# A change to a kernel

A Trainium2 kernel in Tile. Each change is traced through the code before it is run; then its result is given, and at the end why.

## The inputs

From the reference program:

~~~python
D_MODEL = 1024
BATCH = 1
SEQ = 1024
DEPTH = 2
GRID_W = 64
CTX_LEN = 256
N_HEADS_A = 4
DH_A = 64
DV_A = 2 * DH_A
WIDTH_A = N_HEADS_A * DV_A
N_HEADS_B = 4
DK_B = 64
DV_B = 64
WIDTH_BK = N_HEADS_B * DK_B
WIDTH_B = N_HEADS_B * DV_B
FN_GROUPS = 4
FN_GROUP_DIM = 64
WIDTH_C = FN_GROUPS * FN_GROUP_DIM
MIX_WIDTH = WIDTH_A + WIDTH_B + WIDTH_C
PROJ_SIZES = (WIDTH_A, WIDTH_A, WIDTH_A, WIDTH_BK, WIDTH_BK, WIDTH_BK, WIDTH_B, WIDTH_B, WIDTH_C)
PROJ_WIDTH = 3 * WIDTH_A + 3 * WIDTH_BK + 2 * WIDTH_B + WIDTH_C
D_FF = 2816
CONV_W = 3
Q_BLOCK = 128
CHUNK = 64
ROPE_BASE = 10000.0
EPS = 1e-6
kernel_name = 'hybrid_diffattn_hgrn2_fnet_convffn_dit'
_drawn_inputs = setup_inputs
def setup_inputs(seed: int = 0) -> dict:
    key = jax.random.key(seed)
    ks = jax.random.split(key, 20)
    f32 = jnp.float32
    def nrm(k, shape, s):
        return s * jax.random.normal(k, shape, f32)
    return {
        'x': nrm(ks[0], (BATCH, SEQ, D_MODEL), 1.0),
        'c': nrm(ks[1], (BATCH, D_MODEL), 1.0),
        'ctx': nrm(ks[2], (BATCH, CTX_LEN, D_MODEL), 1.0),
        'c_ctx': nrm(ks[3], (D_MODEL,), 1.0),
        'w_ada': nrm(ks[4], (DEPTH, D_MODEL, 6 * D_MODEL), 0.5 * D_MODEL ** -0.5),
        'b_ada': nrm(ks[5], (DEPTH, 6 * D_MODEL), 0.02),
        'norm1_w': 1.0 + nrm(ks[6], (DEPTH, D_MODEL), 0.05),
        'norm2_w': 1.0 + nrm(ks[7], (DEPTH, D_MODEL), 0.05),
        'w_in': nrm(ks[8], (DEPTH, D_MODEL, PROJ_WIDTH), D_MODEL ** -0.5),
        'lam_qk': nrm(ks[9], (DEPTH, 4, DH_A), 0.1),
        'subln_w': 1.0 + nrm(ks[10], (DEPTH, DV_A), 0.05),
        'lb_param': nrm(ks[11], (DEPTH, 2, WIDTH_BK), 0.5),
        'hgrn_norm_w': 1.0 + nrm(ks[12], (DEPTH, DV_B), 0.05),
        'w_fnet': nrm(ks[13], (DEPTH, WIDTH_C, WIDTH_C), WIDTH_C ** -0.5),
        'w_out': nrm(ks[14], (DEPTH, MIX_WIDTH, D_MODEL), MIX_WIDTH ** -0.5),
        'w_up': nrm(ks[15], (DEPTH, D_MODEL, 2 * D_FF), D_MODEL ** -0.5),
        'conv_w': jnp.array([0.0, 1.0, 0.0], f32)[None, :, None] + nrm(ks[16], (DEPTH, CONV_W, 2 * D_FF), 0.2),
        'conv_b': nrm(ks[17], (DEPTH, 2 * D_FF), 0.02),
        'w_down': nrm(ks[18], (DEPTH, D_FF, D_MODEL), D_FF ** -0.5),
        'final_norm_w': 1.0 + nrm(ks[19], (D_MODEL,), 0.05),
    }
def setup_inputs(seed=0):
    import zlib
    import numpy as np
    out = dict(_drawn_inputs(seed))
    spreads = {}
    factors = {'norm1_w': 2.907,
     'lam_qk': 8.0,
     'subln_w': 4.249,
     'hgrn_norm_w': 8.0,
     'conv_b': 6.539,
     'norm2_w': 4.65}
    for name, (base, spread) in spreads.items():
        noise = np.random.default_rng([zlib.crc32(name.encode()), seed]).standard_normal(out[name].shape)
        drawn = base * np.exp(spread * noise) if base else spread * noise
        out[name] = __import__('jax').numpy.asarray(drawn.astype(out[name].dtype))
    for name, factor in factors.items():
        out[name] = (out[name] * factor).astype(out[name].dtype)
    return out
~~~

## The kernel

This version passes the check below. Parts that the changes do not touch are left out, as marked.

~~~python
import math
from contextlib import ExitStack
import concourse.bass as bass
import concourse.tile as tile
from concourse import mybir
from concourse._compat import with_exitstack
F32 = mybir.dt.float32
BF16 = mybir.dt.bfloat16
F32R = mybir.dt.float32r
AF = mybir.ActivationFunctionType
ALU = mybir.AluOpType
AX = mybir.AxisListType
PSUM = bass.MemoryType.PSUM
P = 128
D = 1024
KD = D // P
CTX = 256
LAT = 1024
T = CTX + LAT
DEPTH = 2
# ... lines 21 to 29 left out
NF = DFF // P
EPS = 1e-6
LAT_CH = [(256, 512), (768, 512)]
CTX_CH = [(0, 256)]
# ... lines 34 to 57 left out
def backbone(ctx: ExitStack, tc: tile.TileContext, xt, cvec, wada, wada0, win, winv, wout, wup, wdown, wfn,
             small, lam4, cst, rope, dft, chm, out, dbg=None):
    nc = tc.nc
    V, S, G, PE, DMA = nc.vector, nc.scalar, nc.gpsimd, nc.tensor, nc.sync
    cp = ctx.enter_context(tc.tile_pool(name="const", bufs=1))
    wp = ctx.enter_context(tc.tile_pool(name="w", bufs=3))
    dp = ctx.enter_context(tc.tile_pool(name="dram", bufs=1, space=bass.MemoryType.DRAM))
    cs = cp.tile([P, NCST], F32, name="cs")
    sm = cp.tile([P, NSM], F32, name="sm")
    DMA.dma_start(out=sm, in_=small)
    DMA.dma_start(out=cs, in_=cst)
# ... lines 69 to 82 left out
    xmd = [dp.tile([KD, P, T], F32, name=f"xmd{l}") for l in range(DEPTH)]
    actd = [dp.tile([NF, P, T], F32, name=f"actd{l}") for l in range(DEPTH)]
    csd = dp.tile([2, D], F32, name="csd")
    mod = [[cp.tile([P, 48], F32, name=f"mod{l}_{s}") for s in range(2)] for l in range(DEPTH)]
# ... lines 87 to 93 left out
    def modcol(l, s, part, k):
        return mod[l][s][:, part * 8 + k: part * 8 + k + 1]
    def load_w(src, n=1024):
        raw = wp.tile([P, 1024], F32, tag="wr", bufs=2, name="wr")
        DMA.dma_start(out=raw[:, :n], in_=src)
        hi = wp.tile([P, 1024], F32R, tag="wh", name="wh")
        S.copy(out=hi[:, :n], in_=raw[:, :n])
        lo = wp.tile([P, 1024], F32R, tag="wl", bufs=2, name="wl")
        G.tensor_tensor(out=lo[:, :n], in0=raw[:, :n], in1=hi[:, :n], op=ALU.subtract)
        return hi, lo
    def terms3(kw):
        first, second = [], []
        for w, c, h in kw:
# ... lines 107 to 123 stand in the diff
        for s in range(2):
            t = pool.tile([P, D], F32, tag=f"cb{s}", bufs=1, name="cb")
            DMA.dma_start(out=t, in_=cvec[s].partition_broadcast(P))
            silus.append(S.activation(out=t, in_=t, func=AF.Silu))
            DMA.dma_start(out=csd[s:s + 1], in_=t[0:1])
            cb.append(t)
        ct = pool.tile([P, KD, 2], F32, tag="ct", bufs=1, name="ct")
        silus.append(S.activation(out=ct, in_=sm[:, SM["c"]:SM["c"] + 16].rearrange("p (k s) -> p k s", s=2), func=AF.Silu))
# ... lines 132 to 136 left out
        ws, raws = [], []
        for i in range(4):
# ... lines 139 to 143 left out
            for j in range(2):
                raw = places[2 + j]
# ... lines 146 to 148 left out
        for i in range(4):
            n0 = i * 2
            for j in range(2):
                raw, n = raws[i * 2 + j], 8 + n0 + j
# ... lines 153 to 189 left out
        n0, n1 = tiles[0], tiles[-1] + 1
        for si in s:
# ... lines 192 to 196 left out
    def ada_halves(pool, l, conds, tiles):
        part = pool.tile([P, 2, 4, len(tiles)], F32, tag="part", name="part")
        for q in range(4):
            cb = pool.tile([P, 2, 256], F32, tag="kts", bufs=2, name="cq")
            for si in conds:
                DMA.dma_start(out=cb[:, si, :], in_=csd[si, q * 256:(q + 1) * 256].partition_broadcast(P))
            for i in range(0, len(tiles), 2):
                raw = pool.tile([P, 2, 256], F32, tag="kts", bufs=2, name="adaq")
                DMA.dma_start(out=raw, in_=wada[l, tiles[i]:tiles[i] + 2, :, q * 256:(q + 1) * 256].rearrange("i p k -> p i k"))
                for j in range(2):
                    for si in conds:
                        junk = pool.tile([P, NLEV, CH], F32, tag="mk", bufs=2, name="adaj")[:, 0:4, :]
                        V.scalar_tensor_tensor(out=junk.rearrange("p l t -> p (l t)"), in0=raw[:, j, :], scalar=1.0, in1=cb[:, si, :], op0=ALU.mult, op1=ALU.mult,
                                               accum_out=part[:, si, q, i + j:i + j + 1])
                yield
        n0, n1 = tiles[0], tiles[-1] + 1
        for si in conds:
            m = mod[l][si][:, n0:n1]
            V.tensor_tensor(out=m, in0=part[:, si, 0], in1=part[:, si, 1], op=ALU.add)
            for q in (2, 3):
                V.tensor_tensor(out=m, in0=m, in1=part[:, si, q], op=ALU.add)
            mod_bias(l, si, n0, n1)
# ... lines 219 to 224 left out
        V.tensor_tensor(out=mod[l][s][:, n0:n1], in0=mod[l][s][:, n0:n1], in1=sm[:, o + n0:o + n1], op=ALU.add)
    def mod_scale(l, s, which, k0=0, k1=KD):
        o = SM["n1" if which == 0 else "n2", l]
        part = 1 if which == 0 else 4
        V.scalar_tensor_tensor(out=scl[l][s][:, which * 8 + k0:which * 8 + k1], in0=mod[l][s][:, part * 8 + k0:part * 8 + k1],
                               scalar=1.0, in1=sm[:, o + k0:o + k1], op0=ALU.add, op1=ALU.mult)
    def ranges(with_ctx):
        return [(256, 1024, 0)] + ([(0, 256, 1)] if with_ctx else [])
    class Rstd:
        def __init__(self, acc, tmp):
            self.acc, self.tmp, self.seen, self.more = acc, tmp, set(), {}
        def add(self, x, t0, n, eng=None):
            r = slice(t0, t0 + n)
            if t0 in self.seen:
                sq = self.tmp(n)
                S.activation(out=sq[:, :n], in_=x[:, r], func=AF.Square)
                if eng is PE:
                    self.more.setdefault(t0, []).append(sq)
                    return
                (eng or V).tensor_tensor(out=self.acc[:, r], in0=self.acc[:, r], in1=sq[:, :n], op=ALU.add)
            else:
                self.seen.add(t0)
                S.activation(out=self.acc[:, r], in_=x[:, r], func=AF.Square)
        def finish(self, ps, t0, n):
            r = self.acc[:, t0:t0 + n]
            parts = [r] + self.more.get(t0, [])
            for i, a in enumerate(parts):
                PE.matmul(ps[:, :n], lhsT=ones, rhs=a[:, :n], start=(i == 0), stop=(i == len(parts) - 1))
            S.activation(out=r, in_=ps[:, :n], func=AF.Ln, scale=1.0 / D, bias=eps_t)
            S.activation(out=r, in_=r, func=AF.Exp, scale=-0.5)
    def four(name, side):
        es = ExitStack()
# ... lines 257 to 263 stand in the diff
                hh, hl = hs[k]
                t = tmp()[:, :n]
# ... lines 266 to 272 stand in the diff
                    S.activation(out=t, in_=t, func=AF.Identity, bias=bias)
                    S.copy(out=hh[:, r], in_=t)
                    G.tensor_tensor(out=hl[:, r], in0=t, in1=hh[:, r], op=ALU.subtract)
    def spill(ep, dst):
        def f(ps, t0, n):
            st = ep.tile([P, 512], F32, tag="st", name="st")
            S.copy(out=st[:, :n], in_=ps)
# ... lines 280 to 286 left out
    def opening(l, hs, ep, pops, ws, steps):
        nts = OPEN
        acc, done = {}, {}
        for ks, chunks in steps:
            for t0, n in chunks:
                for k in ks:
                    for (nt, isq), w in zip(nts, ws):
# ... lines 294 to 296 left out
                        if key not in acc:
                            acc[key], done[key] = pops[t0 >= CTX].tile([P, 512], F32, tag="o", name="o"), 0
                        for a, b in terms3([(w, k * P, hs[k])]):
                            PE.matmul(acc[key][:, :n], lhsT=a, rhs=b[:, t0:t0 + n], start=(done[key] == 0), stop=(done[key] == 3 * KD - 1))
                            done[key] += 1
                for nt, isq in nts:
                    if done.get((nt, t0)) == 3 * KD:
                        spill(ep, pj[l][0, isq])(acc[nt, t0][:, :n], t0, n)
    def mixers(l, hs, hpool, epool, ep, hside, oside):
        last = l == DEPTH - 1
# ... lines 307 to 322 stand in the diff
                    for k in range(4):
                        for wi, hi in ((0, 0), (0, 1), (1, 0)):
                            terms.append((wi, hs[i * 4 + k][hi], w[wi][:, k * 256:(k + 1) * 256]))
                terms.sort(key=lambda x: x[0])
                for i in range(0, T // P, 2):
                    ps = psg.tile([P, 2, 256], F32, tag="g", name="gv")
                    for z in range(2):
                        for m, (_, a, b) in enumerate(terms):
                            PE.matmul(ps[:, z, :], lhsT=a[:, (i + z) * P:(i + z + 1) * P], rhs=b, start=(m == 0), stop=(m == len(terms) - 1))
# ... lines 332 to 346 stand in the diff
                    for i in range(2):
                        gemm(WT[22 + i], qch, spill(ep, ud[l][i]), ada)
                    mark("hgrn1")
                    hgrn_pair(l, 1, gp, psx, gemm, gemm_v, both, qch)
                    mark("fill1")
                    gemm_v(0, ada)
                    head(2, ada)
                    for _ in ada:
                        pass
                zpools = [tc.tile_pool(name=f"za{l}", bufs=1, side=oside)]
# ... lines 357 to 366 left out
                def late(h):
# ... lines 368 to 372 left out
                    for isq in range(2):
                        for t0, n in ([] if isq and last else CTX_CH) + [(CTX + a, W) for a in range(0, LAT, W)]:
                            cs_ = slice(t0, t0 + n)
                            raw = rpp.tile([P, W], F32, tag="raw", bufs=nb, name="raw")
# ... lines 377 to 401 left out
                with tc.tile_pool(name=f"fnet{l}", bufs=1, side=oside) as fp:
# ... lines 403 to 411 left out
        zpools.append(tc.tile_pool(name=f"zb{l}", bufs=1, side=oside))
# ... lines 413 to 418 left out
        with tc.tile_pool(name=f"att{l}", bufs=2, side=hside) as ap, tc.tile_pool(name=f"psa{l}", bufs=2, space=PSUM) as pst, \
                tc.tile_pool(name=f"psb{l}", bufs=2, space=PSUM) as ptt, \
                tc.tile_pool(name=f"ropes{l}", bufs=1, side=hside) as rp:
            rps.append(rp)
            mark("att")
            early, over = attention(l, ap, zs, lambda h: zs.append(late(h)), pst, ptt)
# ... lines 425 to 427 left out
        with tc.issue_after(early.ins):
            ms = [load_merge(l, k, mtile(pool, tag), last) for k, pool, tag in places]
# ... lines 430 to 432 left out
        G.tensor_scalar(out=mp[:, 0, :n], in0=x[:, :n], scalar1=1.0, scalar2=None, op0=ALU.mult)
        G.tensor_tensor(out=mp[:, 1, :n], in0=x[:, :n], in1=mp[:, 0, :n], op=ALU.subtract)
        DMA.dma_start(out=mgd[l][k, :, :, t0:t0 + n].rearrange("i p t -> p i t"), in_=mp[:, :, :n].bitcast(F32))
    def merge_scaled(l, k, t0, n, ps, scale, pool, tag, bufs):
        mp = pool.tile([P, 2, 512], F32R, tag=tag, bufs=bufs, name="mp")
        S.activation(out=mp[:, 0, :n], in_=ps[:, :n], func=AF.Copy, scale=scale)
        V.scalar_tensor_tensor(out=mp[:, 1, :n], in0=ps[:, :n], scalar=scale, in1=mp[:, 0, :n], op0=ALU.mult, op1=ALU.subtract)
        DMA.dma_start(out=mgd[l][k, :, :, t0:t0 + n].rearrange("i p t -> p i t"), in_=mp[:, :, :n].bitcast(F32))
    def load_merge(l, k, m, last):
        for t0, n in LAT_CH + ([] if last else CTX_CH) if k == NH - 1 else [(CTX, LAT) if last else (0, T)]:
            DMA.dma_start(out=m[:, :, t0:t0 + n].bitcast(F32), in_=mgd[l][k, :, :, t0:t0 + n].rearrange("i p t -> p i t"))
        return k, (m[:, 0, :], m[:, 1, :])
# ... lines 445 to 483 stand in the diff
        S.activation(out=w[:, :n], in_=w[:, :n], func=AF.Exp, scale=-1.0)
        S.activation(out=w[:, :n], in_=w[:, :n], func=AF.Ln, bias=one_t)
        g = gp.tile([P, 512], F32, tag="g", bufs=2, name="g")
        V.scalar_tensor_tensor(out=g[:, :n], in0=ps, scalar=0.0, in1=w[:, :n], op0=ALU.min, op1=ALU.subtract)
# ... lines 488 to 490 left out
    def hgrn_pair(l, p, gp, psx, gemm, gemm_v, both, qch):
        last = l == DEPTH - 1
        NCK = T // CH
# ... lines 494 to 498 left out
        ds = gp.tile([P, 2, NCK, CH], F32, tag="ds", name="ds")
# ... lines 500 to 536 left out
        for t0, n in segs(both):
# ... lines 538 to 566 left out
        S.activation(out=dec, in_=tb, func=AF.Exp)
# ... lines 568 to 573 left out
        before = [{orders[d][i]: orders[d][i - 1] for i in range(1, NCK)} for d in range(2)]
        for t0, n in segs(qch):
# ... lines 576 to 592 left out
                    E = gp.tile([P, 2, SG], F32, tag="E", bufs=2, name="E")
# ... lines 594 to 661 left out
        DMA.dma_start(out=wf, in_=wfn[l])
        cm = fp.tile([P, 2, 2, P], F32, name="cm")
        DMA.dma_start(out=cm, in_=chm)
        for t0, L, s in ranges(with_ctx):
# ... lines 666 to 695 left out
                u2 = fp.tile([P, 3], F32, tag="u2", bufs=2, name="u2")
# ... lines 697 to 730 left out
        last = l == DEPTH - 1
        q0 = 256 if last else 0
        def prep(h):
            if len(zs) == h:
                more(h)
            zk, zq, zl = zs[h]
            vt = ap.tile([P, T // P, P], F32, tag="vt", name="vt")
            anchor[h] = DMA.dma_start(out=vt, in_=vd[l][h // 2, :, h % 2 * P:(h % 2 + 1) * P].rearrange("(g p) v -> p g v", p=P))
            oh = ap.tile([P, 10, P], F32, tag="oh", name="oh")
            st = ap.tile([P, 4, 10], F32, tag="st", name="st")
            heads[h] = {"zk": zk, "zq": zq, "zl": zl, "vt": vt, "oh": oh, "st": st}
# ... lines 742 to 800 left out
                w["at"] = ap.tile([P, 10, P], F32, tag="at", name="at")
# ... lines 802 to 808 left out
        def product(i):
            h, qs = work[i]
            w, hd = keep[i], heads[h]
            m, a = len(qs), qs[0]
            op = ptt.tile([P, 2, P], F32, tag="t", name="op")
            nb = w["nk"] // P
            for k in range(m):
                for j in range(nb):
                    heads["mm"] = PE.matmul(op[:, k, :], lhsT=w["at"][:, k * nb + j, :], rhs=hd["vt"][:, j, :], start=(j == 0), stop=(j == nb - 1))
            V.tensor_copy(out=hd["oh"][:, a:a + m, :], in_=op[:, :m, :])
            for qt in qs:
                jk = ap.tile([P, P], F32, tag="jk", name="jk")
                S.activation(out=jk, in_=hd["oh"][:, qt, :], func=AF.Square, accum_out=hd["st"][:, 2, qt:qt + 1])
# ... lines 822 to 858 left out
    class Blocks:
# ... lines 860 to 864 left out
        def room(self, pool):
            xt = [pool.tile([P, 512], F32R, tag=f"xt{i}", name="xt") for i in range(16)]
            hs = self.hs
# ... lines 868 to 870 left out
        def scaled(self, k, r, s):
            x = self.xs[k][:, r]
            V.scalar_tensor_tensor(out=x, in0=x, scalar=scl[self.l][s][:, 8 + k:9 + k], in1=self.rs[:, r], op0=ALU.mult, op1=ALU.mult)
            return x
        def parts(self, x, bias, hi, lo):
            S.activation(out=hi, in_=x, func=AF.Identity, bias=bias)
            V.scalar_tensor_tensor(out=lo, in0=x, scalar=bias, in1=hi, op0=ALU.add, op1=ALU.subtract)
        def add(self, chunk):
            t0, n = chunk
            l, xs, r = self.l, self.xs, slice(t0, t0 + n)
# ... lines 881 to 892 stand in the diff
            b2 = self.b2 = [modcol(l, 0, 3, 4 + k) for k in range(4)]
            b11, b12, b22 = ([xs[i + k][:, h] for k in range(4)] for i, h in ((0, H0), (0, H1), (4, H1)))
# ... lines 895 to 905 stand in the diff
                self.split(V, b11[k], self.T2[k])
            for k in range(4):
                V.scalar_tensor_tensor(out=b12[k], in0=b22[k], scalar=self.db[:, k:k + 1], in1=b12[k], op0=ALU.add, op1=ALU.subtract)
# ... lines 909 to 918 stand in the diff
            eng.tensor_tensor(out=to[1], in0=x, in1=to[0], op=ALU.subtract)
        def fourth(self, pool):
# ... lines 921 to 947 stand in the diff
                try:
                    rest.send(after.ins)
                except StopIteration:
                    pass
        turn_w = [0]
        def split(x, r=slice(0, 1024)):
            turn_w[0] += 1
            h = wp.tile([P, 1024], F32R, tag="wh", name="wh")
            w = nrm.tile([P, 1024], F32R, tag="wl2", bufs=1, name="wl") if turn_w[0] % 3 == 0 else wp.tile([P, 1024], F32R, tag="wl", bufs=2, name="wl")
            S.copy(out=h[:, r], in_=x[:, r])
            V.tensor_tensor(out=w[:, r], in0=x[:, r], in1=h[:, r], op=ALU.subtract)
            return h, w
        def bank(name):
            return psp.tile([P, 512], F32, tag="s", name=name)
        def product(ps, w, c, ops, first):
            todo = [(w[i], k, ops[k][j]) for i, k, j in [(0, k, j) for k in range(4) for j in range(2)] + [(1, k, 0) for k in range(4)]]
            for i, (a, k, b) in enumerate(todo):
                PE.matmul(ps, lhsT=a[:, c + k * P:c + (k + 1) * P], rhs=b, start=(first and i == 0), stop=(i == len(todo) - 1), skip_group_check=True)
        def context(w):
            if last:
                return None
            ps = pcp.tile([P, 256], F32, tag="gc", bufs=2, name="gc")
            for h in range(2):
                product(ps, w, h * 512, [tuple(x[:, 0:256] for x in hs[h * 4 + k]) for k in range(4)], h == 0)
            return ps
        class Job:
            pass
        def load(j):
            j.r2 = nrm.tile([P, 1024], F32, tag="wr2", bufs=2 if last else 1, name="wr2")
# ... lines 977 to 994 stand in the diff
            V.tensor_tensor(out=q[:, q1], in0=q[:, q2], in1=a11, op=ALU.subtract)
# ... lines 996 to 1001 stand in the diff
            j.B = bank("pB")
            def p6():
                product(j.E, w, 0, blocks.T2, False)
                S.copy(out=u1[:, q2], in_=j.E)
            def p5():
                product(j.B, w, 512, blocks.T1, True)
                S.copy(out=u2[:, q2], in_=j.B)
            for x in (p5, p6) if j.f == 0 else (p6, p5):
                x()
        def third(j):
            w = split(j.r1)
            product(j.E, w, 0, blocks.T3, False)
# ... lines 1014 to 1030 stand in the diff
            return cvs[turn_cv[0] % len(cvs)]
        def conv(nt, u, c):
            cv = nextcv()
            tap = [sm[:, cw + nt * 3 + j:cw + nt * 3 + j + 1] for j in range(3)]
            for src, t0, n in ([] if last else [(c, 0, 256)]) + [(u, 256, 1024)]:
                S.activation(out=cv[:, t0:t0 + n], in_=src, func=AF.Identity, scale=tap[1], bias=sm[:, cb + nt:cb + nt + 1])
                V.scalar_tensor_tensor(out=cv[:, t0 + 1:t0 + n], in0=src[:, 0:n - 1], scalar=tap[0], in1=cv[:, t0 + 1:t0 + n], op0=ALU.mult, op1=ALU.add)
                done = V.scalar_tensor_tensor(out=cv[:, t0:t0 + n - 1], in0=src[:, 1:n], scalar=tap[2], in1=cv[:, t0:t0 + n - 1], op0=ALU.mult, op1=ALU.add)
            return cv, done
        def gate(j):
            j.g, done = conv(j.f, u1, j.c1)
            fill(done, 1)
        def close(j):
            v, done = conv(NF + j.f, u2, j.c2)
            fill(done, 1)
            silu = S.activation(out=j.g[:, lo:], in_=j.g[:, lo:], func=AF.Silu)
            if j.f == NF - 1:
                with tc.issue_after(silu.ins):
# ... lines 1049 to 1069 stand in the diff
                fourth(before)
            if not ahead:
# ... lines 1072 to 1090 stand in the diff
        def fill(after, n):
            for _ in range(n):
                try:
                    rest.send(after.ins)
                except StopIteration:
                    pass
        def down(fs):
            ws = [(load_w(wdown[l, f]), a) for f, a in fs]
            for d in range(KD):
                terms = terms3([(w, d * P, act) for w, act in ws])
                for t0, n in LAT_CH + ([] if last else CTX_CH):
                    r = slice(t0, t0 + n)
                    ps = psp.tile([P, 512], F32, tag="s", name="gl") if t0 else pcp.tile([P, 256], F32, tag="gc", bufs=2, name="gc")
                    for j, (a, b) in enumerate(terms):
                        PE.matmul(ps[:, :n], lhsT=a, rhs=b[:, r], start=(j == 0), stop=(j == len(terms) - 1))
                    done = V.scalar_tensor_tensor(out=xs[d][:, r], in0=ps[:, :n], scalar=modcol(l, 0 if t0 else 1, 5, d), in1=xs[d][:, r],
                                                  op0=ALU.mult, op1=ALU.add)
                fill(done, d % 2)
        def down_last(fs, norm):
            ws = [(load_w(wdown[l, f]), a) for f, a in fs]
            before = None
            chunks = LAT_CH[:1] + [(768, 256), (1024, 256)] if last else LAT_CH + CTX_CH
            for ci, (t0, n) in enumerate(chunks):
                r = slice(t0, t0 + n)
                step = 4 if ci == 0 else 1
                for d0 in range(0, KD, step):
# ... lines 1117 to 1122 left out
                    for d in dd:
                        V.scalar_tensor_tensor(out=xs[d][:, r], in0=pss[d], scalar=modcol(l, 0 if t0 else 1, 5, d), in1=xs[d][:, r],
                                               op0=ALU.mult, op1=ALU.add)
                        norm.add(xs[d], t0, n, G if ci < 2 and d % 2 == 0 else PE if t0 == 1024 and d > 3 else V)
                        if before and d == (3 if n == 512 else 6):
                            norm.finish(psp.tile([P, 512], F32, tag="s", name="ss"), *before)
                before = (t0, n)
            return before
# ... lines 1131 to 1150 stand in the diff
    prepool = tc.tile_pool(name="pre0", bufs=1, side="right")
    pre = prepool.__enter__()
    n1 = tc.tile_pool(name="n1", bufs=1, side="right")
    np_ = n1.__enter__()
    wpool, wps = four("wa", "left")
    pspool, pops, ps0 = open_psum(0)
    mark("norm1_0")
    norm = Rstd(np_.tile([P, T], F32, tag="acc", name="acc"), lambda n: np_.tile([P, 512], F32, tag="sq", bufs=3, name="sq"))
    def ntmp():
# ... lines 1160 to 1166 left out
    def finish_x(t0, n):
        norm.finish(ps0.tile([P, 512], F32, tag="a", bufs=2, name="ss"), t0, n)
# ... lines 1169 to 1184 left out
    hs = htiles(hps)
    epool = tc.tile_pool(name="stage0", bufs=2, side="left")
    ep = epool.__enter__()
    def steps0():
        there = {LAT_CH[0]: 0}
        for k in range(0, KD, 2):
# ... lines 1191 to 1197 stand in the diff
            if late:
                mark("norm1_0")
                norm_x(*late)
                finish_x(*late)
                there[late] = 0
    opening(0, hs, ep, pops, ws0, steps0())
    if True:
        lq = ntmp().rearrange("p (l i d) -> p l i d", l=DEPTH, d=DH)
        DMA.dma_start(out=lq, in_=lam4)
        lt = ntmp()[:, :256].rearrange("p (l i d) -> p l i d", l=DEPTH, d=DH)
        V.tensor_tensor(out=lt, in0=lq[:, :, 0:4:2, :], in1=lq[:, :, 1:4:2, :], op=ALU.mult)
        ls = pre.tile([P, DEPTH, 2], F32, tag="ls", name="ls")
        V.tensor_reduce(out=ls, in_=lt, axis=AX.X, op=ALU.add)
# ... lines 1211 to 1221 left out
        V.tensor_tensor(out=lw[:, 0, :], in0=x0, in1=x1, op=ALU.max)
        V.tensor_tensor(out=lw[:, 1, :], in0=x0, in1=lw[:, 0, :], op=ALU.subtract)
        V.tensor_tensor(out=lw[:, 2, :], in0=x1, in1=lw[:, 0, :], op=ALU.subtract)
# ... lines 1225 to 1229 left out
        V.tensor_tensor(out=lx[:, 0, :], in0=lx[:, 1, :], in1=lx[:, 2, :], op=ALU.add)
        S.activation(out=lx[:, 0, :], in_=lx[:, 0, :], func=AF.Ln)
        V.tensor_tensor(out=lbt[:, 0, :], in0=lw[:, 2, :], in1=lx[:, 0, :], op=ALU.subtract)
        V.tensor_tensor(out=lbt[:, 1, :], in0=lw[:, 1, :], in1=lx[:, 0, :], op=ALU.subtract)
        V.tensor_tensor(out=lbt[:, 2, :], in0=x0, in1=x1, op=ALU.subtract)
    for p_ in (n1, pspool, prepool, xpool):
        p_.__exit__(None, None, None)
# ... lines 1237 to 1246 stand in the diff
                    mod_scale(l, s, 1)
            n0 = n1
            yield
    def ada_rest(pool):
        cqs = [pool.tile([P, 256], F32, tag=f"cq{i}", name="cq") for i in range(2)]
        raws = [pool.tile([P, 256], F32, tag=f"adaq{i}", name="adaq") for i in range(2)]
        yield from ada_quarters(pool, 0, (0, 1), range(40, 48), cqs, raws)
# ... lines 1254 to 1263 left out
        t = pool.tile([P, LAT if latents else T], F32, tag=tag, name="xs")
# ... lines 1265 to 1267 left out
    for l in range(DEPTH):
        last = l == DEPTH - 1
        src = [xt[k] for k in range(KD)] if l == 0 else [xsd[k] for k in range(KD)]
        hside, oside = ("left", "right")[::1 - 2 * (l % 2)]
        ms, mpools, over = mixers(l, hs, hpool, epool, ep, hside, oside)
        held = []
        def pool(name, side, bufs=1):
            held.append(tc.tile_pool(name=f"{name}{l}", bufs=bufs, side=side))
# ... lines 1276 to 1278 left out
        nrm = pool("nrm", hside)
        base = len(held)
        pspool = tc.tile_pool(name=f"psbc{l}", bufs=8 if last else 6, space=PSUM)
        psp = pspool.__enter__()
        pcpool = tc.tile_pool(name=f"psc{l}", bufs=2, space=PSUM)
        pcp = pcpool.__enter__() if not last else None
        acc = nrm.tile([P, T], F32, name="acc")
        q = nrm.tile([P, 1024], F32, name="q")
        p1 = nrm.tile([P, 512], F32, name="p1")
        squares = {n: [t[:, a:a + n] for t, w in ((q, 1024), (p1, 512)) for a in range(0, w, n)] for n in (256, 512)}
        def norm_of():
            def tmp(n):
                squares[n].append(squares[n].pop(0))
                return squares[n][-1]
            return Rstd(acc, tmp)
        norm = norm_of()
        hs = [m for _, m in ms]
        place = tc.tile_pool(name=f"xt{l}", bufs=1, side=hside)
        xb, xa = (tc.tile_pool(name=f"x{n}{l}", bufs=1, side=oside) for n in "ba")
        xbp, xap = xb.__enter__(), xa.__enter__()
        xs = [columns((xap if k < 4 else xbp), f"x{k}", last) for k in range(KD)]
# ... lines 1300 to 1309 stand in the diff
            blocks.add(chunk)
            mark("wout")
        xa.__exit__(None, None, None)
        fourth = tc.tile_pool(name=f"t4{l}", bufs=1, side=hside)
        blocks.fourth(fourth.__enter__())
        xb.__exit__(None, None, None)
        fpool = tc.tile_pool(name=f"ffn{l}", bufs=1, side=oside)
        fp = fpool.__enter__()
# ... lines 1318 to 1324 stand in the diff
        xs = [columns(xp, f"x{k}", last) for k in range(KD)]
        late, norm = phase_down(l, xs, hs, psp, pcp, cvs, norm_of, acts, rest)
        rs = norm.acc
        for p_ in (fpool, *mpools):
            p_.__exit__(None, None, None)
        tp_ = pool("tmp", hside)
        def ftmp():
            return tp_.tile([P, T], F32, tag="t", bufs=3, name="t")
        if not last:
            pcpool.__exit__(None, None, None)
            pspool.__exit__(None, None, None)
            mark("norm1_1")
            for k in range(KD):
                DMA.dma_start(out=xsd[k][:, CTX:], in_=xs[k][:, CTX:])
            hpool, hps = four(f"h{l + 1}", oside)
# ... lines 1340 to 1353 stand in the diff
            opening(l + 1, hs, ep, pops, [load_w(win[l + 1, nt]) for nt, _ in OPEN], steps())
        else:
            mark("final")
            norm.finish(psp.tile([P, 512], F32, tag="s", name="ss"), *late)
            for t0, n in LAT_CH[:1] + [(768, 256), (1024, 256)]:
                for k in range(KD):
                    x = xs[k][:, t0:t0 + n]
# ... lines 1361 to 1401 left out
    for si, L in enumerate((LAT, CTX)):
# ... lines 1403 to 1410 left out
    for si, L in enumerate((LAT, CTX)):
# ... lines 1412 to 1471 left out
~~~

## The check

Each version is built for the chip and then run in the instruction-level simulator with its race detector on. The run must end, and the outputs must be finite and agree with the reference within bounds. A version can fail by a data race, a semaphore race, a deadlock, NaN or inf, wrong values, a read of memory that it has not written, or a refusal by the build. The simulator fills memory that was never written with NaN and refuses most reads of bytes that still belong to an earlier tile. Tile gives a tile its slot at its first write; tiles of one tag take their slots in the order in which the code first writes them, while other ready work may be reordered; a deadlock over slots is found when the kernel is built.

## Change 1, to the kernel above

~~~diff
--- before.py
+++ after.py
@@ -107,17 +107,12 @@
             first += [(w[0][:, c:c + P], h[0]), (w[0][:, c:c + P], h[1])]
             second.append((w[1][:, c:c + P], h[0]))
         return first + second
-    def ada_tiles(fp, l, s, tiles, cb, eng_of, junks):
+    def ada_tiles(fp, l, s, tiles, cb, junk):
         for n in tiles:
             raw = fp.tile([P, D], F32, tag="adaw", bufs=3, name="adaw")
             DMA.dma_start(out=raw, in_=wada[l, n])
             for si in s:
-                acc = mod[l][si][:, n:n + 1]
-                if eng_of() is V:
-                    V.scalar_tensor_tensor(out=junks[0], in0=raw, scalar=1.0, in1=cb[si], op0=ALU.mult, op1=ALU.mult, accum_out=acc)
-                else:
-                    G.tensor_tensor(out=junks[1], in0=raw, in1=cb[si], op=ALU.mult)
-                    S.activation(out=junks[1], in_=junks[1], func=AF.Copy, accum_out=acc)
+                V.scalar_tensor_tensor(out=junk, in0=raw, scalar=1.0, in1=cb[si], op0=ALU.mult, op1=ALU.mult, accum_out=mod[l][si][:, n:n + 1])
     silus = []
     def ada_start(pool, psp, wpools):
         cb = []
@@ -257,7 +252,7 @@
         return es, [es.enter_context(tc.tile_pool(name=f"{name}{i}", bufs=1, side=side)) for i in range(4)]
     def htiles(hps):
         return [tuple(hps[k // 2].tile([P, T], F32R, tag=f"{t}{k}", name=t) for t in ("hh", "hl")) for k in range(KD)]
-    def modulated(xs, rs, l, which, chunks, tmp, hs, ks=range(KD), even=0):
+    def modulated(xs, rs, l, which, chunks, tmp, hs, ks=range(KD), on_v=(0,)):
         for t0, n in chunks:
             s, r = 0 if t0 else 1, slice(t0, t0 + n)
             for k in ks:
@@ -266,7 +261,7 @@
                 bias = modcol(l, s, 0 if which == 0 else 3, k)
                 V.scalar_tensor_tensor(out=t, in0=xs[k][:, r], scalar=scl[l][s][:, which * 8 + k:which * 8 + k + 1], in1=rs[:, r],
                                        op0=ALU.mult, op1=ALU.mult)
-                if k % 2 == even:
+                if k % 2 in on_v:
                     S.activation(out=hh[:, r], in_=t, func=AF.Identity, bias=bias)
                     V.scalar_tensor_tensor(out=hl[:, r], in0=t, scalar=bias, in1=hh[:, r], op0=ALU.add, op1=ALU.subtract)
                 else:
@@ -307,16 +302,16 @@
         both = LAT_CH + CTX_CH
         qch = LAT_CH if last else both
         with tc.tile_pool(name=f"psx{l}", bufs=3, space=PSUM) as psx, tc.tile_pool(name=f"psg{l}", bufs=3, space=PSUM) as psg:
-            def gemm(nt, chunks, evac, also=()):
+            def gemm(nt, chunks, evac, also=iter(())):
                 w = load_w(win[l, nt])
                 for t0, n in chunks:
                     ps = psg.tile([P, 512], F32, tag="g", name="g")
                     for i, (a, b) in enumerate(terms3([(w, k * P, hs[k]) for k in range(KD)])):
                         PE.matmul(ps[:, :n], lhsT=a, rhs=b[:, t0:t0 + n], start=(i == 0), stop=(i == 3 * KD - 1))
                     evac(ps[:, :n], t0, n)
-                    for _ in also:
-                        break
-            def gemm_v(j, also=()):
+                    for _ in range(l + 1):
+                        next(also, None)
+            def gemm_v(j, also=iter(())):
                 ws = [load_w(winv[l, j, i]) for i in range(2)]
                 terms = []
                 for i, w in enumerate(ws):
@@ -332,15 +327,15 @@
                     st = ep.tile([P, 2, 256], F32, tag="st", name="st")
                     S.copy(out=st, in_=ps)
                     DMA.dma_start(out=vd[l][j, i * P:(i + 2) * P, :].rearrange("(g p) v -> p g v", p=P), in_=st)
-                    for _ in also:
-                        break
-            def head(h, also=()):
+                    for _ in range(l + 1):
+                        next(also, None)
+            def head(h, also=iter(())):
                 gemm(4 + h, both, spill(ep, pj[l][h, 0]), also)
                 gemm(h, qch, spill(ep, pj[l][h, 1]), also)
             if True:
                 with tc.tile_pool(name=f"hgrn{l}", bufs=1, side=oside) as gp:
                     mark("hgrn0")
-                    ada = ada_halves(gp, l, (0, 1) if l == 0 else (0,), range(16, 24))
+                    ada = ada_halves(gp, l, (0, 1), range(16, 24)) if l == 0 else ada_halves(gp, l, (0,), range(16, 32))
                     hgrn_pair(l, 0, gp, psx, gemm, gemm_v, both, qch)
                     mark("fill0")
                     head(1, ada)
@@ -445,39 +440,47 @@
     def wout_all(l, xs, ms, psp, pcp, xsrc, norm, ada, over, before_last):
         last = l == DEPTH - 1
         lo = 256 if last else 0
-        late = None
-        for ds in [[0, 1]] + [[d] for d in range(2, KD - 2)] + [[KD - 2, KD - 1]]:
-            ws = []
-            for d in ds:
-                DMA.dma_start(out=xs[d][:, lo:], in_=xsrc[d][:, lo:])
-                ws.append(load_w(wout[l, d]))
-            end = ds[-1] == KD - 1
-            if end:
+        ctx_ = [] if last else CTX_CH
+        def some(d, w, t0, n):
+            r = slice(t0, t0 + n)
+            ps = psp.tile([P, 512], F32, tag="s", name="gl") if t0 else pcp.tile([P, 256], F32, tag="gc", bufs=2, name="gc")
+            for i, (a, b) in enumerate(terms3([(w, k * P, m) for k, m in ms[:-1]]) + terms3([(w, k * P, m) for k, m in ms[-1:]])):
+                with tc.issue_after(over.ins):
+                    PE.matmul(ps[:, :n], lhsT=a, rhs=b[:, r], start=(i == 0), stop=(i == 3 * KD - 1))
+            V.scalar_tensor_tensor(out=xs[d][:, r], in0=ps[:, :n], scalar=modcol(l, 0 if t0 else 1, 2, d), in1=xs[d][:, r],
+                                   op0=ALU.mult, op1=ALU.add)
+            DMA.dma_start(out=xmd[l][d, :, r], in_=xs[d][:, r])
+            norm.add(xs[d], t0, n)
+        def finish(t0, n):
+            norm.finish(psp.tile([P, 512], F32, tag="s", name="ss"), t0, n)
+        def load(d):
+            DMA.dma_start(out=xs[d][:, lo:], in_=xsrc[d][:, lo:])
+            return load_w(wout[l, d])
+        for ds in [0, 1], [2], [3]:
+            ws = [load(d) for d in ds]
+            for t0, n in LAT_CH + ctx_:
+                for d, w in zip(ds, ws):
+                    some(d, w, t0, n)
+            if not last or ds != [2]:
+                next(ada, None)
+        for d in range(4, KD):
+            w = load(d)
+            for t0, n in ctx_ + LAT_CH[:1]:
+                some(d, w, t0, n)
+            if d % 2 if last else d < 6:
+                next(ada, None)
+        for d in range(4, KD):
+            some(d, load_w(wout[l, d]), *LAT_CH[1])
+            if d == 4:
+                for c in ctx_ + LAT_CH[:1]:
+                    finish(*c)
+                    yield c
+            if d == 5:
                 for _ in ada:
                     pass
-                before_last()
-            ctx_ = [] if last else CTX_CH
-            for t0, n in ctx_ + LAT_CH if end else LAT_CH + ctx_:
-                r = slice(t0, t0 + n)
-                for d, w in zip(ds, ws):
-                    ps = psp.tile([P, 512], F32, tag="s", name="gl") if t0 else pcp.tile([P, 256], F32, tag="gc", bufs=2, name="gc")
-                    for i, (a, b) in enumerate(terms3([(w, k * P, m) for k, m in ms[:-1]]) + terms3([(w, k * P, m) for k, m in ms[-1:]])):
-                        with tc.issue_after(over.ins):
-                            PE.matmul(ps[:, :n], lhsT=a, rhs=b[:, r], start=(i == 0), stop=(i == 3 * KD - 1))
-                    V.scalar_tensor_tensor(out=xs[d][:, r], in0=ps[:, :n], scalar=modcol(l, 0 if t0 else 1, 2, d), in1=xs[d][:, r],
-                                           op0=ALU.mult, op1=ALU.add)
-                    DMA.dma_start(out=xmd[l][d, :, r], in_=xs[d][:, r])
-                    if late:
-                        norm.finish(psp.tile([P, 512], F32, tag="s", name="ss"), *late)
-                        yield late
-                        late = None
-                    norm.add(xs[d], t0, n)
-                if end:
-                    late = (t0, n)
-            for _ in ds[:-1] or ds:
-                next(ada, None)
-        norm.finish(psp.tile([P, 512], F32, tag="s", name="ss"), *late)
-        yield late
+        before_last()
+        finish(*LAT_CH[1])
+        yield LAT_CH[1]
     def logsig(gp, ps, n, want_m):
         w = gp.tile([P, 512], F32, tag="w", bufs=2, name="w")
         S.activation(out=w[:, :n], in_=ps, func=AF.Abs)
@@ -881,12 +884,7 @@
             if t0 != H1.start:
                 s = 0 if t0 else 1
                 for k in range(KD):
-                    x, to, bias = self.scaled(k, r, s), [h[:, r] for h in self.hs[k]], modcol(l, s, 3, k)
-                    if k % 2:
-                        S.activation(out=x, in_=x, func=AF.Identity, bias=bias)
-                        self.split(G, x, to)
-                    else:
-                        self.parts(x, bias, *to)
+                    self.parts(self.scaled(k, r, s), modcol(l, s, 3, k), *(h[:, r] for h in self.hs[k]))
                 return
             o = 3 * 8
             V.tensor_tensor(out=self.db, in0=mod[l][0][:, o + 4:o + 8], in1=mod[l][0][:, o:o + 4], op=ALU.subtract)
@@ -895,11 +893,8 @@
             self.t2 = b11
             for k in range(4):
                 self.scaled(k, H1, 0)
-                if k % 2:
-                    V.scalar_tensor_tensor(out=b11[k], in0=b12[k], scalar=modcol(l, 0, 3, k), in1=b11[k], op0=ALU.add, op1=ALU.subtract)
-                else:
-                    V.tensor_tensor(out=b11[k], in0=b12[k], in1=b11[k], op=ALU.subtract)
-                self.split(G, b11[k], self.T1[k])
+                V.tensor_tensor(out=b11[k], in0=b12[k], in1=b11[k], op=ALU.subtract)
+                self.split(V, b11[k], self.T1[k])
             for k in range(4):
                 self.scaled(4 + k, H1, 0)
                 V.scalar_tensor_tensor(out=b11[k], in0=b22[k], scalar=b2[k], in1=b11[k], op0=ALU.add, op1=ALU.subtract)
@@ -909,10 +904,7 @@
                 self.split(G, b12[k], self.T3[k])
             b21 = [xs[4 + k][:, H0] for k in range(4)]
             for k in range(4):
-                if k % 2:
-                    V.tensor_tensor(out=b21[k], in0=b21[k], in1=b11[k], op=ALU.subtract)
-                else:
-                    V.scalar_tensor_tensor(out=b21[k], in0=b21[k], scalar=b2[k], in1=b11[k], op0=ALU.add, op1=ALU.subtract)
+                V.scalar_tensor_tensor(out=b21[k], in0=b21[k], scalar=b2[k], in1=b11[k], op0=ALU.add, op1=ALU.subtract)
                 self.parts(b22[k], b2[k], *self.B22[k])
         def split(self, eng, x, to):
             S.copy(out=to[0], in_=x)
@@ -921,27 +913,21 @@
             self.T4 = [tuple(pool.tile([P, 512], F32R, tag=f"t4{k}{i}", name="t4") for i in range(2)) for k in range(4)]
             for k in range(4):
                 self.split(G, self.xs[4 + k][:, H0], self.T4[k])
-    def prep_act(l, hs, raw, f, late=None):
-        last = l == DEPTH - 1
-        DMA.dma_start(out=raw[:, 256 if last else 0:], in_=actd[l][f, :, 256 if last else 0:])
+    def load_act(l, raw, f):
+        lo = 256 if l == DEPTH - 1 else 0
+        DMA.dma_start(out=raw[:, lo:], in_=actd[l][f, :, lo:])
+        return raw
+    def prep_act(l, hs, raw, f):
+        lo = 256 if l == DEPTH - 1 else 0
         ah, al = hs[f % KD]
-        def some(r):
-            S.copy(out=ah[:, r], in_=raw[:, r])
-            G.tensor_tensor(out=al[:, r], in0=raw[:, r], in1=ah[:, r], op=ALU.subtract)
-        if late is None:
-            some(slice(256 if last else 0, T))
-        else:
-            some(slice(256, T))
-            if not last:
-                late.append(lambda: some(slice(0, 256)))
+        S.copy(out=ah[:, lo:], in_=raw[:, lo:])
+        G.tensor_tensor(out=al[:, lo:], in0=raw[:, lo:], in1=ah[:, lo:], op=ALU.subtract)
         return ah, al
-    def phase_up(l, blocks, psp, pcp, fp, nrm, q, p1, cvs, rest):
+    def phase_up(l, blocks, psp, pcp, nrm, q, p1):
         last = l == DEPTH - 1
         lo = 256 if last else 0
         cw, cb = SM["cw", l], SM["cb", l]
         hs = blocks.hs
-        next(rest, None)
-        u1, u2 = (fp.tile([P, 1024], F32, name=t) for t in ("u1", "u2"))
         q1, q2 = slice(0, 512), slice(512, 1024)
         def fill(after, n):
             for _ in range(n):
@@ -977,18 +963,18 @@
             DMA.dma_start(out=j.r2, in_=wup[l, NF + j.f])
         def begin(f):
             j = Job()
-            j.f = f
+            j.f, j.c2 = f, None
             j.r1 = wp.tile([P, 1024], F32, tag="wr", bufs=2, name="wr")
             DMA.dma_start(out=j.r1, in_=wup[l, f])
             j.w1 = split(j.r1)
             j.E = bank("pE")
             product(j.E, j.w1, 0, blocks.B11, True)
-            S.copy(out=p1, in_=j.E)
             return j
         def more(j):
             j.A = bank("pA")
             product(j.A, j.w1, 512, blocks.B21, True)
             j.c1 = context(j.w1)
+            j.w1 = None
         def sums(j):
             a11, a12, a21, a22 = j.r1[:, q1], j.r1[:, q2], j.r2[:, q1], j.r2[:, q2]
             V.tensor_tensor(out=q[:, q2], in0=a21, in1=a22, op=ALU.add)
@@ -996,6 +982,7 @@
             V.tensor_tensor(out=a11, in0=a11, in1=a21, op=ALU.subtract)
             V.tensor_tensor(out=a12, in0=a12, in1=q[:, q1], op=ALU.subtract)
         def first(j):
+            S.copy(out=p1, in_=j.E)
             V.tensor_tensor(out=u1[:, q1], in0=j.A, in1=p1, op=ALU.add)
         def second(j):
             w = split(q)
@@ -1014,17 +1001,14 @@
             V.tensor_tensor(out=u2[:, q2], in0=j.E, in1=u2[:, q2], op=ALU.add)
             product(j.B, w, 512, blocks.B22, False)
             fill(V.tensor_tensor(out=u1[:, q2], in0=j.B, in1=u1[:, q2], op=ALU.add), 1)
+        def second_context(j):
+            w = split(j.r2, q2 if last and j.f else slice(0, 1024))
+            j.c2 = context(w)
+            return w
         def fourth(j):
-            w = split(j.r2, q2 if last and j.f else slice(0, 1024))
-            if j.f == 0:
-                j.D = bank("pD")
-                for h, ops in enumerate((blocks.B11, blocks.B21)):
-                    product(j.D, w, h * 512, ops, h == 0)
-                S.copy(out=u2[:, q1], in_=j.D)
-            j.c2 = context(w)
-            if j.f:
-                product(j.E, w, 512, blocks.T4, False)
-                S.copy(out=u2[:, q1], in_=j.E)
+            w = second_context(j) if j.c2 is None else split(j.r2, q2)
+            product(j.E, w, 512, blocks.T4, False)
+            S.copy(out=u2[:, q1], in_=j.E)
         turn_cv = [0]
         def nextcv():
             turn_cv[0] += 1
@@ -1049,21 +1033,29 @@
                     S.preload_act_table_set("natural_log_exp_and_others")
             G.tensor_tensor(out=v[:, lo:], in0=j.g[:, lo:], in1=v[:, lo:], op=ALU.mult)
             DMA.dma_start(out=actd[l][j.f, :, lo:], in_=v[:, lo:])
+        def regular(j):
+            w = second_context(j)
+            j.D = bank("pD")
+            for h, ops in enumerate((blocks.B11, blocks.B21)):
+                product(j.D, w, h * 512, ops, h == 0)
         j = begin(0)
         load(j)
         more(j)
-        first(j)
-        fourth(j)
-        sums(j)
+        regular(j)
         ahead = None
         if last:
             ahead = begin(1)
             load(ahead)
             more(ahead)
+        fp, cvs, rest = yield
+        next(rest, None)
+        u1, u2 = (fp.tile([P, 1024], F32, name=t) for t in ("u1", "u2"))
+        first(j)
+        S.copy(out=u2[:, q1], in_=j.D)
+        sums(j)
         second(j)
         third(j)
         gate(j)
-        late = []
         for f in range(1, NF):
             before, j = j, ahead or begin(f)
             if f > 1:
@@ -1072,19 +1064,21 @@
                 load(j)
                 more(j)
             ahead = None
+            if f == NF - 1:
+                second_context(j)
             close(before)
             first(j)
             sums(j)
             second(j)
             if f == NF - 1:
-                acts = [prep_act(l, hs, nextcv(), i, late) for i in range(2)]
+                acts = [prep_act(l, hs, raw, 0), prep_act(l, hs, load_act(l, nextcv(), 1), 1)]
             third(j)
+            if f == NF - 2:
+                raw = load_act(l, nextcv(), 0)
             gate(j)
         fourth(j)
-        for some in late:
-            some()
         close(j)
-        return acts
+        yield acts
     def phase_down(l, xs, hs, psp, pcp, cvs, norm_of, acts, rest):
         last = l == DEPTH - 1
         lo = 256 if last else 0
@@ -1131,20 +1125,19 @@
         for d in range(KD):
             DMA.dma_start(out=xs[d][:, lo:], in_=xmd[l][d, :, lo:])
         def prep(f):
-            return f, prep_act(l, hs, cvs[f % len(cvs)], f)
+            return f, prep_act(l, hs, load_act(l, cvs[f % len(cvs)], f), f)
         todo = list(enumerate(acts)) + [prep(f) for f in (2, 3)]
-        for f in range(0, NF - 2, 2):
-            down(todo[:2])
-            todo = todo[2:]
-            todo += [prep(f_) for f_ in range(f + 4, min(f + 6, NF))]
+        n = len(todo)
+        for size in [1] + [2] * 9 + [1]:
+            down(todo[:size])
+            todo = todo[size:]
+            while len(todo) < 4 and n < NF:
+                todo.append(prep(n))
+                n += 1
         for _ in rest:
             pass
         norm = norm_of()
         return down_last(todo, norm), norm
-    turn = [0]
-    def eng():
-        turn[0] += 1
-        return G if turn[0] % 3 == 1 else V
     xpool = tc.tile_pool(name="x0", bufs=1, side="right")
     xp = xpool.__enter__()
     xs = [xp.tile([P, T], F32, tag=f"x{k}", name="xs") for k in range(KD)]
@@ -1191,7 +1184,7 @@
             late = {2: LAT_CH[1], 4: CTX_CH[0]}.get(k)
             for c, k0 in there.items():
                 mark("mod1_0")
-                modulated(xs, norm.acc, 0, 0, [c], ntmp, hs, range(k0, k + 2), 2 if c[0] == 256 else 0)
+                modulated(xs, norm.acc, 0, 0, [c], ntmp, hs, range(k0, k + 2), () if c[0] == 256 else (0,))
                 mark("open0")
                 yield range(k0, k + 2), [c]
                 there[c] = k + 2
@@ -1237,10 +1230,10 @@
     def ada_wout(pool, l):
         cond = (0, 1) if l == 0 else (0,)
         cb = load_c([pool.tile([P, D], F32, tag=f"cb{i}", name="cb") for i in cond])
-        junks = [pool.tile([P, D], F32, tag=f"junk{i}", name="junk") for i in range(2)]
-        n0 = 24
-        for n1 in (28, 31, 34, 37, 40) if l == 0 else (29, 34, 40, 44, 48):
-            ada_tiles(pool, l, cond, range(n0, n1), cb, eng, junks)
+        junk = pool.tile([P, D], F32, tag="junk", name="junk")
+        n0 = 24 if l == 0 else 32
+        for n1 in (28, 31, 34, 37, 40) if l == 0 else (36, 40, 43, 46, 48):
+            ada_tiles(pool, l, cond, range(n0, n1), cb, junk)
             for s in cond:
                 mod_bias(l, s, n0, n1)
                 if n1 == 40:
@@ -1300,10 +1293,12 @@
         blocks = Blocks(l, xs, norm.acc, hs, nrm.tile([P, 4], F32, tag="db", name="db"))
         mark("ada")
         ada = ada_wout(pool("ada", hside), l)
+        up = phase_up(l, blocks, psp, pcp, nrm, q, p1)
         def before_last():
             while len(held) > base:
                 close()
             blocks.room(place.__enter__())
+            next(up)
         mark("wout")
         for chunk in wout_all(l, xs, ms, psp, pcp, src, norm, ada, over, before_last):
             mark(f"norm2_{l}")
@@ -1318,7 +1313,7 @@
         mark(f"ffn_{l}")
         cvs = [fp.tile([P, T], F32, name=f"cv{i}") for i in range(2)] + [acc]
         rest = none(None) if last else ada_rest(fp)
-        acts = phase_up(l, blocks, psp, pcp, fp, nrm, q, p1, cvs, rest)
+        acts = up.send((fp, cvs, rest))
         fourth.__exit__(None, None, None)
         place.__exit__(None, None, None)
         xp = pool(f"x{l + 1}_", hside)
@@ -1340,14 +1335,14 @@
             hs = htiles(hps)
             epool = tc.tile_pool(name=f"stage{l + 1}", bufs=2, side=oside)
             ep = epool.__enter__()
-            modulated(xs, rs, l + 1, 0, LAT_CH, ftmp, hs)
+            modulated(xs, rs, l + 1, 0, LAT_CH, ftmp, hs, on_v=(0, 1))
             pspool, pops, ps0 = open_psum(l + 1)
             def steps():
                 mark("open1")
                 yield range(KD), LAT_CH[:1]
                 norm.finish(ps0.tile([P, 512], F32, tag="a", bufs=2, name="ss"), *late)
                 mark("norm1_1")
-                modulated(xs, rs, l + 1, 0, [late], ftmp, hs)
+                modulated(xs, rs, l + 1, 0, [late], ftmp, hs, on_v=(0, 1))
                 mark("open1")
                 yield range(KD), LAT_CH[1:]
                 yield range(KD), [late]
~~~

### Trace

1. The hunks, in order.
 - `ada_tiles`: one `junk` tile, all work on V.
 - `modulated`: `even` becomes the tuple `on_v`.
 - `gemm`, `gemm_v`, `head`: `also` is an iterator, advanced `l + 1` times.
 - `ada_halves` at l=1 covers tiles 16..31.
 - `wout_all`: new loop order. `before_last` is called after all eight d.
 - `Blocks.add`: all `parts`; xs keeps no bias.
 - `load_act`/`prep_act`: the load is split off, no `late`.
 - `phase_up` becomes a generator in two parts. `p1` is copied in `first`; `regular` and `second_context` are new.
 - `phase_down`: group sizes 1, nine 2s, 1.
 - `eng` is removed; `ada_wout` ranges change.
 - The main loop uses `next(up)` and `up.send(...)`; `modulated` gets `on_v=(0, 1)`.

2. Modulation columns. Are 16..47 written before they are read? At l=0, `ada_halves` gives 16..23 and `ada_wout` starts at 24 with stops 28, 31, 34, 37, 40. `next(ada)` runs three times for `[0,1],[2],[3]`, then at d=4 and d=5: five. So column 40 and the `mod_scale` at `n1 == 40` precede the first yield in the second d loop. At l=1, `ada_halves` gives 16..31 and the stops are 36, 40, 43, 46, 48. `[0,1]` and `[3]` advance it twice, reaching 40 before the yield; d=5 and d=7 reach 46, and `for _ in ada` at d == 5 reaches 48. All this is before `before_last` closes the ada pool. Closed.

3. `ada_halves` at l=1. `part` is `[P, 2, 4, 16]`, 512 bytes against 256; the pool total cannot be formed from the printed lines, but the growth is 256 bytes. There are 32 yields. Does a live `cq` on tag `kts` (two slots) starve `hgrn_pair(l, 1, ...)`? Before it, `head(1)` has 3+2 chunks and the two `ud` gemms 2+2, so 9 calls of 2 nexts: 18 yields, two into the third quarter of 8. One `cq` is live there. With one next each over quarters of 4, the old trips stopped at 9, one into the third quarter: also one `cq` live and no raw. The slot occupancy seen by the second pair is therefore unchanged. `next(also, None)` on a spent generator or on `iter(())` is harmless, and `for _ in ada` drains the rest.

4. `wout_all` order. All d finish the context and 256..767 before the loop on `*LAT_CH[1]`. Is a chunk normalised before all eight squares are in? At d=4 of the last loop, the context and `LAT_CH[0]` have had `norm.add` for d 0..7. `LAT_CH[1]` is finished after d=7. The yield lets `blocks.add` overwrite `hs` columns; `hs` are the merge tiles that wout reads. The remaining wout matmuls for d=5..7 read only 768..1279, while `add` writes 0..255 and 256..767. No live column is lost. `xs[d]` is scaled in place only in finished columns, after the xmd DMA in program order, which Tile tracks.

5. `add` before `room`. The early branch uses `self.hs`, `self.scaled`, `self.parts`. `hs` comes in through the `Blocks` constructor, as `room` itself reads `self.hs`. `room` then precedes both `next(up)` and the H1 branch.

6. Algebra in the H1 branch. With x unbiased everywhere: b12 - b11 needs no bias, as both carry that of column k. T2 = (b22 + b2) - T1. T3 = (b22 + db) - b12, where db = b2 - b1. T4 = (b21 + b2) - T2, and b21 is now unbiased for odd k too. `parts` forms x+bias on S and (x+bias)-hi on V. All agree with the intended blocks; operands are SBUF columns and `[P,1]` scalars, legal on those engines.

7. `phase_up` up to its yield. It starts at `next(up)`, after `room`. `begin(0)` reads B11, `more` B21, `regular` both, `context` `hs[:, 0:256]`. Their sources, H0 and the context, were written by the two earlier `add` calls; the defining lines of B11 and B21 are left out. Does it touch `u1`, `u2`, `cvs` or `rest` early? None of `begin`, `load`, `more`, `second_context`, `regular` does; those names are bound by `fp, cvs, rest = yield` and the second line after. `next(rest, None)` precedes any `fill`.

8. PSUM. At l=0 tag `s` has six: E, A, D live, plus the `ss` tile of `finish`, plus later B. At l=1 there are eight: E, A, D, E1, A1, then `ss`, then B. Fits. Is E changed before its late copy to `p1`? The next write to E is p6 in `second(j)`, after `first(j)`. `q` and `p1` serve as norm squares until `finish`, and are next written after the yield. D is copied to `u2[:, q1]` before `gate` and `close`. The Trainium skill says that a matmul without `first_mm` adds where an earlier matmul set the bits, and each group here keeps its own bank.

9. Tag `gc`, two slots, at f = NF-1, l=0. Live: `before.c2` and `j.c1`. Now `second_context(j)` writes a third tile before `close(before)` in program text. Does that lock? The release of `before.c2` depends on `conv(NF + j.f, u2, j.c2)` of `before`. Those S and V instructions read `u2` and a `cv` tile, filled by earlier work, and need no matmul behind the waiting one. The split's wh/wl tiles are held meanwhile, but the conv takes none. So the conv can proceed and frees the slot; it is a stall. At job 0, c1 and c2 fill both slots; c1 is freed by `gate(j)` before `more(1)`.

10. Last job's context against `prep_act`. `prep_act` overwrites `hs[0]` and `hs[1]` from column 0 at l=0. Both contexts of job NF-1, `more(j)` and `second_context(j)`, come earlier. `fourth` then takes `split(j.r2, q2)` and reads columns 512.. only, which it wrote. At l=1 `context` returns None, so `second_context` splits twice; the first pair is merely unused. The latent columns were already overwritten at this place in the older form.

11. `cvs`, three tiles. At f=NF-2: raw takes x0, `gate` x1; at NF-1: `close(before)` v x2, `prep_act(raw, 0)` reads x0, `load_act(nextcv(), 1)` rewrites x0 afterwards, `gate` x1, `close` x2. The g in x1 is consumed in `close(before)`. Before that, x1 held g of NF-3, consumed in its close. Closed.

12. `phase_down`. Consumed 1, then 2 nine times, then 1: 20 of 22. `n` is 4 after the first four; after the first group 5, after eight pairs 21, after the ninth 22 with three left, then two for `down_last`. At most four tiles of `hs[f % 8]` are pending, so none is overwritten unread.

13. Names. `turn` and `eng` have no printed use left; `on_v=()` for the chunk at 256 repeats the old `even=2`. `acts = up.send(...)` receives `yield acts`. Most of lines 139-189, which may hold other callers, are left out.

14. Weighing. The riskiest new access is the early third `gc` tile; the close's independent conv reads end it. Next is the early use of H0 blocks, ended by the `LAT_CH[0]` yield before `next(up)`. The 256 extra bytes in the hgrn pool remain unsummed. No fault is found, and the forecast is a pass.

Verdict before the run: it passes the check (chance of passing: 82 in 100).

### Result

The version passed the check. It also gave the right result on a Trainium2 chip.

## Why change 1 passed

A near version deadlocked:

~~~text
DeadlockException: Deadlock detected!
Tile gl_16089 (needed by I-16097, InstMatmult from kernel.py::1113) is waiting for a slot of tag 's' of pool 'psbc0' (bufs=6); all of that tag's slots are held by gl_16036, gl_16037, gl_16038, gl_16039, gl_16087, gl_16088.
Tile wr_16480 (needed by I-16481, InstDMACopy from kernel.py::98) is waiting for a slot of tag 'wr' (without tag= or offset=, a tile's tag is its name) of pool 'w' (bufs=2); all of that tag's slots are held by wr_16030, wr_16474.
[cut]
~~~

From that version to this one:

~~~diff
--- before.py
+++ after.py
@@ -975,4 +975,5 @@
             product(j.A, j.w1, 512, blocks.B21, True)
             j.c1 = context(j.w1)
+            j.w1 = None
         def sums(j):
             a11, a12, a21, a22 = j.r1[:, q1], j.r1[:, q2], j.r2[:, q1], j.r2[:, q2]
@@ -1033,11 +1034,13 @@
             G.tensor_tensor(out=v[:, lo:], in0=j.g[:, lo:], in1=v[:, lo:], op=ALU.mult)
             DMA.dma_start(out=actd[l][j.f, :, lo:], in_=v[:, lo:])
+        def regular(j):
+            w = second_context(j)
+            j.D = bank("pD")
+            for h, ops in enumerate((blocks.B11, blocks.B21)):
+                product(j.D, w, h * 512, ops, h == 0)
         j = begin(0)
         load(j)
         more(j)
-        w = second_context(j)
-        j.D = bank("pD")
-        for h, ops in enumerate((blocks.B11, blocks.B21)):
-            product(j.D, w, h * 512, ops, h == 0)
+        regular(j)
         ahead = None
         if last:
@@ -1126,5 +1129,5 @@
         todo = list(enumerate(acts)) + [prep(f) for f in (2, 3)]
         n = len(todo)
-        for size in [1] + [2] * 9:
+        for size in [1] + [2] * 9 + [1]:
             down(todo[:size])
             todo = todo[size:]
~~~

The place most easily broken is the handover to `down_last`. It keeps every weight of `ws` in use across all chunks, while `load_w` gives `lo` the tag `wl` with `bufs=2`. At most two weights may therefore remain.

With `for size in [1] + [2] * 9 + [1]`, `down` consumes 20 of the 22 blocks and `down_last` gets two. The near version's `[1] + [2] * 9` consumed 19 and passed it three. The third `lo` then waits for a slot whose holder is still needed by later chunks, and those chunks also need the third weight.

The ids agree. From `wr_16030`, one load's six ids (three tiles, three instructions) end just before `gl_16036`. Between `gl_16039` and `gl_16087` lie 47 ids, which is 36 matmuls (three weights, three terms, four `d`) plus 11 update and norm instructions; two weights would give 35. So `wr_16030` is likely the third weight's raw tile, held because the subtraction that reads it cannot write `lo`. The full `s` tag and the waiting `wr_16480` follow from that stall.

The deciding rule is the slot rule in the task, applied to the code's `bufs=2`; the printed message never names `wl`. The one-line loop edit alone was not run.

The trace in hindsight. The forecast was right. Step 12 comes nearest to the deciding fact: "after the ninth 22 with three left, then two for `down_last`". The recount agrees, but the step tests those two only against the reuse of `hs[f % 8]`, never against the two `wl` slots, so the real risk stayed unclosed. One detail is false: step 2's "column 40" should be column 39, since the stop 40 is exclusive; at l=0 `ada_rest` covers 40..47, which the step did not trace. The result settles for the build the unsummed 256 bytes in step 3 and the third `gc` tile in step 9. Steps 7 and 13 rested on left-out lines, the definitions of B11 and B21 and other callers; the chip's right result covers both.

To carry over. When a change regroups weight tiles loaded together and used across several chunks, work out the size of every group, including the remainder handed to the last call, and compare it with the smallest `bufs` among the tags of the load.
